# A change to a kernel

A Trainium2 kernel in Tile for eight cores. Each change is traced through the code before it is run; then its result is given, and at the end why.

## The inputs

From the reference program:

~~~python
D_MODEL = 1024
BATCH = 1
SEQ = 1024
DEPTH = 2
N_A = DEPTH // 2
N_B = DEPTH - N_A
N_HEADS = 16
HEAD_DIM = D_MODEL // N_HEADS
CONV_W = 31
FFN_DIM = 2816
FFN_CONV_W = 3
PLE_DIM = 256
Q_BLOCK = 128
LN_EPS = 1e-5
DN_ALPHA = (2.0 * DEPTH) ** 0.25
DN_BETA = (8.0 * DEPTH) ** -0.25
kernel_name = "yoco_conformer_stickbreaking_hybrid"
_drawn_inputs = setup_float32
def setup_float32(seed: int = 0) -> dict:
    key = jax.random.key(0)
    ks = jax.random.split(key, 32)
    D, F = D_MODEL, FFN_DIM
    def nrm(k, shape, scale):
        return jax.random.normal(k, shape, jnp.float32) * scale
    return {
        "x": nrm(ks[0], (BATCH, SEQ, D), 1.0),
        "p": nrm(ks[1], (DEPTH, BATCH, SEQ, PLE_DIM), 1.0),
        "a_pw1_w": nrm(ks[2], (N_A, D, 2 * D), D ** -0.5),
        "a_pw1_b": nrm(ks[3], (N_A, 2 * D), 0.02),
        "a_dw_w": nrm(ks[4], (N_A, CONV_W, D), CONV_W ** -0.5),
        "a_dw_b": nrm(ks[5], (N_A, D), 0.02),
        "a_ln_g": 1.0 + nrm(ks[6], (N_A, D), 0.02),
        "a_ln_b": nrm(ks[7], (N_A, D), 0.02),
        "a_pw2_w": nrm(ks[8], (N_A, D, D), D ** -0.5 * DN_BETA),
        "a_pw2_b": nrm(ks[9], (N_A, D), 0.02),
        "b_wq": nrm(ks[10], (N_B, D, D), D ** -0.5),
        "kv_wk": nrm(ks[11], (D, D), D ** -0.5),
        "kv_wv": nrm(ks[12], (D, D), D ** -0.5 * DN_BETA),
        "b_wo": nrm(ks[13], (N_B, D, D), D ** -0.5 * DN_BETA),
        "ln_mix_g": 1.0 + nrm(ks[14], (DEPTH, D), 0.02),
        "ln_mix_b": nrm(ks[15], (DEPTH, D), 0.02),
        "ffn_w_up": nrm(ks[16], (DEPTH, D, F), D ** -0.5),
        "ffn_w_gate": nrm(ks[17], (DEPTH, D, F), D ** -0.5),
        "ffn_conv_w": nrm(ks[18], (DEPTH, FFN_CONV_W, F), FFN_CONV_W ** -0.5),
        "ffn_conv_b": nrm(ks[19], (DEPTH, F), 0.02),
        "ffn_w_down": nrm(ks[20], (DEPTH, F, D), F ** -0.5 * DN_BETA),
        "ple_w_gate": nrm(ks[21], (DEPTH, D, D), D ** -0.5),
        "ple_w_proj": nrm(ks[22], (DEPTH, PLE_DIM, D), PLE_DIM ** -0.5 * DN_BETA),
        "ln_ffn_g": 1.0 + nrm(ks[23], (DEPTH, D), 0.02),
        "ln_ffn_b": nrm(ks[24], (DEPTH, D), 0.02),
    }
def setup_float32(seed=0):
    import zlib
    import numpy as np
    out = dict(_drawn_inputs(seed))
    spreads = {}
    factors = {'a_pw1_b': 8.0,
     'a_dw_b': 6.757,
     'a_ln_g': 62.629,
     'a_ln_b': 66.828,
     'a_pw2_b': 23.549,
     'ffn_conv_b': 8.0}
    for name, (base, spread) in spreads.items():
        noise = np.random.default_rng([zlib.crc32(name.encode()), seed]).standard_normal(out[name].shape)
        drawn = base * np.exp(spread * noise) if base else spread * noise
        out[name] = __import__('jax').numpy.asarray(drawn.astype(out[name].dtype))
    for name, factor in factors.items():
        out[name] = (out[name] * factor).astype(out[name].dtype)
    return out
def setup_inputs():
    return {k: jnp.asarray(v).astype(jnp.bfloat16) for k, v in setup_float32(0).items()}
~~~

## The kernel

This version passes the check below.

~~~python
import numpy as np
import ml_dtypes
import concourse.bass as bass
from concourse import mybir
BF = mybir.dt.bfloat16
F32 = mybir.dt.float32
F16 = mybir.dt.float16
ACTF = mybir.ActivationFunctionType
OP = mybir.AluOpType
ALPHA = float((2.0 * 2) ** 0.25)
EPS = 1e-5
MASKV = -60000.0
D = 1024
TAPS = 31
FS = 352
MW = (128, 128, 96)
def input_shard_spec():
    c8 = ("core_a", "core_b", "hbm")
    return {
        "a_dw_w": (None, None, c8),
        "a_dw_b": (None, c8),
        "b_wq": (None, None, c8),
        "kv_wk": (None, c8),
        "kv_wv": (None, c8),
        "ffn_w_up": (None, None, c8),
        "ffn_w_gate": (None, None, c8),
        "ffn_conv_w": (None, None, c8),
        "ffn_conv_b": (None, c8),
    }
def _constants():
    i = np.arange(128)
    ident = np.eye(128)
    negl = -(i[:, None] >= i[None, :]).astype(np.float64)
    negone = -np.ones((128, 128))
    mask = np.where(i[:, None] < i[None, :], 0.0, MASKV)
    mean = np.full((128, 128), 1.0 / D)
    ident2 = (i[:, None] % 64 == np.arange(64)[None, :]).astype(np.float64)
    cb = np.concatenate([ident, ident2, negl, negone, mask, mean], axis=1).astype(np.float32)
    pair = 0.5 * (i[:, None] % 64 == i[None, :] % 64)
    meanf = np.full((128, 128), 1.0 / D)
    neghalf = np.full((128, 64), -0.5)
    eps = np.concatenate([np.zeros((128, 1)), np.full((128, 1), EPS / 128)], axis=1)
    cf = np.concatenate([pair, meanf, neghalf, eps, np.ones((128, 128))], axis=1).astype(np.float32)
    return cb.astype(ml_dtypes.bfloat16), cf
def kernel(tc, ins, outs):
    nc = tc.nc
    G8 = [list(range(8))]
    out = outs[0]
    cb_np, cf_np = _constants()
    cb_d = nc.inline_tensor(cb_np, name="cst_b")
    cf_d = nc.inline_tensor(cf_np, name="cst_f")
    pid_sp = nc.sync.partition_id()
    pid_pl = nc.gpsimd.partition_id()
    with (
        tc.sbuf_pool(name="P", bufs=1) as P,
        tc.sbuf_pool(name="U", bufs=1) as U,
        tc.sbuf_pool(name="U2", bufs=1) as U2,
        tc.psum_pool(name="PS", bufs=1) as PS,
        tc.manual_schedule(),
    ):
        def big(name):
            return PS.tile([128, 2, 512], F32, name=name, tag="big", bufs=3, offset=0)
        def one(name):
            return PS.tile([128, 512], F32, name=name, tag="one", bufs=6, offset=0)
        def bank(name, i):
            return PS.tile([128, 512], F32, name=name, tag=f"b{i}", bufs=1, offset=i * 2048)
        def warm(n):
            ps = one(f"warm{len(warms)}")
            warms.append(ps)
            for k in range(n):
                nc.tensor.matmul(ps[:], pw1[:, 0, 0, :], x0T[0][:, 0, :], start=True, stop=True)
        warms = []
        def sm(name):
            return PS.tile([128, 512], F32, name=name, tag="sm", bufs=2, offset=12288)
        cb = P.tile([128, 704], BF, name="cb")
        cf = P.tile([128, 450], F32, name="cf")
        nc.sync.dma_start(out=cb[:, 0:192], in_=cb_d[:, 0:192])
        def sync_dep(ins, on):
            tc.add_manual_dep(
                ins.ins, on.ins.name, mybir.DependencyInfo(mybir.DependencyClass.Sync, mybir.DependencyReason.DATA)
            )
        bulk = []
        tick = P.tile([1, 8], F32, name="tick")
        def pace():
            return nc.gpsimd.memset(tick[:, 0:1], 0.0)
        def table(func):
            nc.scalar.activation(tick[:, 4:5], tick[:, 4:5], func)
        def load(out_ap, in_ap, after=None):
            d = nc.sync.dma_start(out=out_ap, in_=in_ap)
            if after is not None:
                sync_dep(d, after)
            if len(bulk) >= 3:
                sync_dep(d, bulk[-3])
            bulk.append(d)
        def load_xtok(h, q):
            if h == 0:
                t = U2.tile([128, 2, D], BF, name=f"xtok{h}{q}", offset=q * 4096)
            else:
                t = U.tile([128, 2, D], BF, name=f"xtok{h}{q}", offset=q * 4096)
            o = h * 512 + q * 256
            for a in range(2 if h + q == 0 else 1):
                n = 1 if h + q == 0 else 2
                nc.sync.dma_start(
                    out=t[:, a:a + n, :], in_=ins["x"][0, o + a * 128:o + (a + n) * 128, :].rearrange("(a p) d -> p a d", p=128)
                )
            return t
        x_tok = {}
        x_tok[0, 0] = load_xtok(0, 0)
        nc.vector.memset(tick[:], 0.0)
        vrow = P.tile([128, 128], BF, name="vrow")
        nc.vector.memset(vrow[:], 0.0)
        nc.scalar.dma_start(out=vrow[0:31, :], in_=ins["a_dw_w"][0])
        nc.scalar.dma_start(out=vrow[31:32, :], in_=ins["a_dw_b"][:, :])
        nc.gpsimd.dma_start(
            out=vrow[32:34, :], in_=ins["a_pw1_b"][0].rearrange("(s n) -> s n", s=2)[:, bass.ds(pid_pl * 128, 128)]
        )
        pw1 = U.tile([128, 8, 2, 128], BF, name="pw1", offset=36864)
        pw1src = ins["a_pw1_w"][0].rearrange("(k p) (s n) -> p k s n", p=128, s=2)
        x_tok[0, 1] = load_xtok(0, 1)
        for s in (1, 0):
            nc.sync.dma_start(out=pw1[:, :, s, :], in_=pw1src[:, :, s, bass.ds(pid_sp * 128, 128)])
        x_tok[1, 0] = load_xtok(1, 0)
        x_tok[1, 1] = load_xtok(1, 1)
        ident = cb[:, 0:128]
        ident2 = cb[:, 128:192]
        negl = cb[:, 192:320]
        negone = cb[:, 320:448]
        maskt = cb[:, 448:576]
        meanw = cb[:, 576:704]
        pairf = cf[:, 0:128]
        meanf = cf[:, 128:256]
        neghalf = cf[:, 256:320]
        epsf = cf[:, 320:322]
        onesf = cf[:, 322:450]
        x0T = []
        def load_xT(h):
            xT = P.tile([128, 8, 512], BF, name=f"x0T{h}", tag=f"XA{h}")
            for q in range(2):
                dst = xT[:, :, q * 256:(q + 1) * 256].rearrange("p (g k) (a t) -> p g k a t", g=2, a=2)
                pss = []
                for g in range(2):
                    ps = one(f"xtr{h}{q}{g}")
                    psb = ps[:].bitcast(BF).rearrange("p (k a t) -> p k a t", k=4, a=2)
                    pss.append(psb)
                for i in range(16):
                    g, k, a = (i // 4 % 2, i % 4, i // 8) if h + q == 0 else (i // 8, i % 4, i // 4 % 2)
                    kk = g * 4 + k
                    nc.tensor.transpose(pss[g][:, k, a, :], x_tok[h, q][:, a, kk * 128:(kk + 1) * 128], ident)
                for g in range(2):
                    psb = pss[g]
                    if g == 0:
                        last = nc.vector.tensor_copy(dst[:, g], psb)
                    else:
                        nc.scalar.copy(dst[:, g], psb)
            x0T.append(xT)
            return last
        load_xT(0)
        vT = P.tile([128, 80], F32, name="vT")
        def vtrans(rows, c0, n):
            ps = sm(f"vps{c0}")
            psb = ps[:].bitcast(BF)
            nc.tensor.transpose(psb[:, 0:128], rows[:], ident)
            nc.vector.tensor_copy(vT[:, c0:c0 + n], psb[:, 0:n])
        vtrans(vrow, 0, 34)
        dwb = vT[:, 31:32]
        ba = vT[:, 32:33]
        bg = vT[:, 33:34]
        lngT = vT[:, 58:66]
        lnbT = vT[:, 66:74]
        def cw(l, k, m):
            c = 34 + m * 6 + l * 3 + k
            return vT[0:MW[m], c:c + 1]
        def cbias(l, m):
            c = 52 + m * 2 + l
            return vT[0:MW[m], c:c + 1]
        diag = U2.tile([128, TAPS, 64], BF, name="diag", offset=8192)
        for a, b in ((0, 16), (16, TAPS)):
            nc.vector.tensor_tensor(
                diag[:, a:b, :], ident2.unsqueeze(1).to_broadcast([128, b - a, 64]),
                vT[:, a:b].unsqueeze(2).to_broadcast([128, b - a, 64]), OP.mult,
            )
        HGO = 8192 + 4096
        hg = U2.tile([128, 32 + 1024], BF, name="hg", offset=HGO)
        nc.vector.memset(hg[:, 0:32], 0.0)
        SGO = HGO + 2112
        def run(gen, n=None):
            while n is None or n > 0:
                if next(gen, done) is done:
                    return
                if n is not None:
                    n -= 1
        done = object()
        def glu(h):
            sg = U2.tile([128, 512], BF, name=f"sg{h}", tag="sg", offset=SGO)
            for s in (1, 0):
                ps = one(f"glu{h}{s}")
                for k in range(8):
                    nc.tensor.matmul(ps[:], pw1[:, k, s, :], x0T[h][:, k, :], start=(k == 0), stop=(k == 7))
                    if k == 3:
                        yield
                if s == 1:
                    nc.scalar.activation(sg[:], ps[:], ACTF.Sigmoid, bias=bg)
                yield
            nc.vector.scalar_tensor_tensor(
                hg[:, 32 + 512 * h:32 + 512 * h + 512], ps[:], ba, sg[:], op0=OP.add, op1=OP.mult
            )
        run(glu(0))
        load_xT(1)
        hsend = []
        for h in range(2):
            t = P.tile([128, 3, 512], BF, name=f"hsend{h}")
            nc.gpsimd.memset(t[96:128, 2, :], 0.0)
            hsend.append(t)
        vrow2 = P.tile([128, 128], BF, name="vrow2")
        nc.vector.memset(vrow2[:], 0.0)
        nc.gpsimd.dma_start(out=vrow2[24:32, :], in_=ins["a_ln_g"][0].rearrange("(k p) -> k p", p=128))
        nc.gpsimd.dma_start(out=vrow2[32:40, :], in_=ins["a_ln_b"][0].rearrange("(k p) -> k p", p=128))
        for m in range(3):
            r0 = m * 6
            nc.gpsimd.dma_start(
                out=vrow2[r0:r0 + 6, 0:MW[m]],
                in_=ins["ffn_conv_w"].rearrange("l k f -> (l k) f")[:, m * 128:m * 128 + MW[m]],
            )
            r1 = 18 + m * 2
            nc.gpsimd.dma_start(out=vrow2[r1:r1 + 2, 0:MW[m]], in_=ins["ffn_conv_b"][:, m * 128:m * 128 + MW[m]])
        def load_sq(name, src, tag, after=None):
            t = P.tile([128, 8, D], BF, name=name, tag=tag)
            v = src.rearrange("(k p) n -> p k n", p=128)
            for q in range(4):
                load(t[:, 2 * q:2 * q + 2, :], v[:, 2 * q:2 * q + 2, :], after if q == 0 else None)
            return t
        nc.sync.dma_start(out=cb[:, 192:704], in_=cb_d[:, 192:704])
        nc.sync.dma_start(out=cf[:], in_=cf_d[:, :])
        pw2b = U.tile([128, 512], BF, name="pw2b", offset=30720)
        for nh in range(2):
            nc.sync.dma_start(
                out=pw2b[nh * 64:nh * 64 + 64, :], in_=ins["a_pw2_b"][0, nh * 512:nh * 512 + 512].partition_broadcast(64)
            )
        xres = []
        for h in range(2):
            t = U.tile([128, 512], BF, name=f"xres{h}", offset=31744 + 1024 * h)
            for nh in range(2):
                nc.sync.dma_start(
                    out=t[nh * 64:nh * 64 + 64, :],
                    in_=ins["x"][0, bass.ds(pid_sp * 64 + h * 512, 64), nh * 512:nh * 512 + 512],
                )
            xres.append(t)
        pw2 = load_sq("pw2", ins["a_pw2_w"][0], "wsq")
        bc = {}
        def load_bc(nm):
            t = P.tile([128, 2, 512], BF, name=f"bc_{nm}")
            for nh in range(2):
                nc.sync.dma_start(
                    out=t[nh * 64:nh * 64 + 64], in_=ins[nm][:, nh * 512:nh * 512 + 512].partition_broadcast(64)
                )
            bc[nm] = t
        def load_ug(l, after=None):
            t = P.tile([128, 8, 2, FS], BF, name=f"wug{l}", tag="wug")
            for i, nm in enumerate(("ffn_w_gate", "ffn_w_up")):
                v = ins[nm][l].rearrange("(k p) f -> p k f", p=128)
                for q in range(2):
                    load(t[:, 4 * q:4 * q + 4, i, :], v[:, 4 * q:4 * q + 4, :], after if i + q == 0 else None)
            return t
        def load_plp(l, after=None):
            pj = P.tile([128, 2, D], BF, name=f"plp{l}", tag="plp")
            load(pj[:], ins["ple_w_proj"][l].rearrange("(k p) n -> p k n", p=128), after)
            return pj
        def load_wd(l, rs, after=None):
            ts = []
            for R in rs:
                t = U.tile([128, 3, D], BF, name=f"wd{l}_{R}", offset=R * 6144)
                base = R * FS
                load(
                    t[:, 0:2, :], ins["ffn_w_down"][l, base:base + 256, :].rearrange("(m p) n -> p m n", p=128),
                    after if R == rs[0] else None,
                )
                load(t[0:96, 2, :], ins["ffn_w_down"][l, base + 256:base + FS, :])
                ts.append(t)
            return ts
        load_bc("ln_mix_g")
        load_bc("ln_mix_b")
        ptok = U.tile([128, 2, 256], BF, name="ptok", offset=33792)
        for h in range(2):
            nc.sync.dma_start(
                out=ptok[h * 64:h * 64 + 64],
                in_=ins["p"][:, 0, bass.ds(pid_sp * 64 + h * 512, 64), :].rearrange("l t f -> t l f"),
            )
        r0 = []
        def make_r0():
            for h in range(2):
                t = P.tile([128, 512], F32, name=f"r0{h}", tag="r", bufs=2)
                nc.vector.scalar_tensor_tensor(t[:], xres[h][:], ALPHA, pw2b[:], op0=OP.mult, op1=OP.add)
                r0.append(t)
        convps, hc_i, xt_i, hs_i = {}, [], {}, {}
        def conv_pe(h):
            ps = [one(f"dw{h}{j}") for j in range(2)]
            convps[h] = ps
            for k in range(TAPS):
                o = 512 * h + k + 2
                j = k % 2
                for q in range(2):
                    c = q ^ j
                    nc.tensor.matmul(
                        ps[j][c * 64:c * 64 + 64, :], diag[q * 64:q * 64 + 64, k, :], hg[q * 64:q * 64 + 64, o:o + 512],
                        start=(k < 2), stop=(k >= TAPS - 2), skip_group_check=True,
                    )
                if j == 1:
                    yield
        def conv_fin(h):
            hc = P.tile([128, 512], BF, name=f"hc{h}", tag=f"asend{h}")
            ps = convps[h]
            cs = P.tile([128, 512], F32, name=f"cs{h}", tag="y", bufs=2)
            for a, b in ((64, 0), (0, 64)):
                if a == 0 or h == 1:
                    nc.scalar.activation(cs[a:a + 64], ps[1][b:b + 64, :], ACTF.Identity, bias=dwb[a:a + 64])
                else:
                    nc.vector.tensor_scalar(cs[a:a + 64], ps[1][b:b + 64, :], dwb[a:a + 64], None, OP.add)
            hc_i.append(nc.vector.tensor_tensor(hc[:], cs[:], ps[0][:], OP.add))
            return hc
        evs, sls = {}, {}
        def cln(h, src):
            pm = one(f"cm{h}")
            for k in range(8):
                nc.tensor.matmul(pm[:, 0:64], meanw, src[:, k, :], start=(k == 0), stop=(k == 7))
            mu = P.tile([128, 64], F32, name=f"cmu{h}", tag="cmu")
            nc.vector.tensor_copy(mu[:], pm[:, 0:64])
            xc = U.tile([128, 8, 64], BF, name=f"cxc{h}", tag="cxc", bufs=2, offset=40960)
            sq = U.tile([128, 8, 64], BF, name=f"csq{h}", tag="csq", offset=46080)
            mub = mu[:].unsqueeze(1).to_broadcast([128, 4, 64])
            for q in range(2):
                nc.vector.tensor_tensor(xc[:, 4 * q:4 * q + 4], src[:, 4 * q:4 * q + 4], mub, OP.subtract)
                nc.scalar.activation(sq[:, 4 * q:4 * q + 4], xc[:, 4 * q:4 * q + 4], ACTF.Square)
            yield
            pq = one(f"cq{h}")
            for k in range(8):
                nc.tensor.matmul(pq[0:64, 0:1], sq[:, k, :], meanw[:, 0:1], start=(k == 0), stop=(k == 7))
            v = P.tile([64, 1], F32, name=f"cvv{h}", tag="cvv")
            nc.vector.tensor_scalar(v[:], pq[0:64, 0:1], EPS, None, OP.add)
            rs = P.tile([64, 1], F32, name=f"crs{h}", tag="crs")
            nc.gpsimd.tensor_tensor(rs[:], v[:], neghalf[0:64, 0:1], OP.pow)
            yield
            dg = P.tile([64, 64], F32, name=f"cdg{h}", tag="cdg")
            nc.vector.tensor_scalar(dg[:], ident[0:64, 0:64], rs[:], None, OP.mult)
            pr = one(f"cr{h}")
            nc.tensor.matmul(pr[:, 0:64], onesf[0:64, :], dg[:], start=True, stop=True)
            xr = U.tile([128, 8, 64], BF, name=f"cxr{h}", tag="cxr", bufs=1, offset=43008)
            sl = U.tile([128, 8, 64], BF, name=f"csl{h}", tag="csl", bufs=2, offset=44032)
            half = lambda t, q: t[:, q * 4:q * 4 + 4]
            col4 = lambda v: v[:, 0:4].unsqueeze(2).to_broadcast([128, 4, 64])
            for q in (1, 0):
                nc.vector.tensor_tensor(
                    half(xr, q), half(xc, q), pr[:, 0:64].unsqueeze(1).to_broadcast([128, 4, 64]), OP.mult
                )
            nc.vector.tensor_tensor(half(xr, 0), half(xr, 0), col4(lngT), OP.mult)
            nc.vector.tensor_tensor(half(xr, 0), half(xr, 0), col4(lnbT), OP.add)
            for k in range(4, 8):
                nc.scalar.activation(sl[:, k, :], xr[:, k, :], ACTF.Silu, scale=lngT[:, k:k + 1], bias=lnbT[:, k:k + 1])
            nc.scalar.activation(half(sl, 0), half(xr, 0), ACTF.Silu)
            sls[h] = sl
            yield
        def tok_mm(ps, lhs, rhs, nk):
            for k in range(nk):
                for nh in range(2):
                    nc.tensor.matmul(
                        ps[nh * 64:nh * 64 + 64, :], lhs(k), rhs(k)[:, nh * 512:nh * 512 + 512],
                        start=(k == 0), stop=(k == nk - 1), skip_group_check=True,
                    )
                if k < nk - 1:
                    yield
        def tok_ln(nm, l, y, gname, bname):
            st = P.tile([128, 6], F32, name=f"st{nm}", tag="st", bufs=2)
            nc.vector.bn_stats(st[:], y[:])
            mv = P.tile([128, 2], F32, name=f"mv{nm}", tag="mv", bufs=2)
            nc.vector.bn_aggr(mv[:], st[:])
            yield
            pp = sm(f"pp{nm}")
            nc.tensor.matmul(pp[:, 0:2], onesf, epsf, start=True, stop=False)
            nc.tensor.matmul(pp[:, 0:2], pairf, mv[:], start=False, stop=True)
            dm = P.tile([128, 1], F32, name=f"dm{nm}", tag="dm", bufs=2)
            nc.vector.tensor_tensor(dm[:], mv[:, 0:1], pp[:, 0:1], OP.subtract)
            v = P.tile([128, 1], F32, name=f"v{nm}", tag="v", bufs=2)
            nc.vector.scalar_tensor_tensor(v[:], dm[:], dm[:], pp[:, 1:2], op0=OP.mult, op1=OP.add)
            rs = P.tile([128, 1], F32, name=f"rs{nm}", tag="rs", bufs=2)
            nc.gpsimd.tensor_tensor(rs[:], v[:], neghalf[:, 0:1], OP.pow)
            yg = P.tile([128, 512], F32, name=f"yg{nm}", tag="yg", bufs=2)
            nc.vector.scalar_tensor_tensor(yg[:], y[:], pp[:, 0:1], bc[gname][:, l, :], op0=OP.subtract, op1=OP.mult)
            yield
            xo = P.tile([128, 512], BF, name=f"xo{nm}", tag="xo", bufs=4)
            for q in range(2):
                nc.vector.scalar_tensor_tensor(
                    xo[:, q * 256:q * 256 + 256], yg[:, q * 256:q * 256 + 256], rs[:],
                    bc[bname][:, l, q * 256:q * 256 + 256], op0=OP.mult, op1=OP.add,
                )
            xos[nm] = xo
            yield
        xos = {}
        def to_T(nm, xo, h):
            ps = sm(f"tr{nm}")
            psb = ps[:].bitcast(BF)[:, 0:512].rearrange("p (f a t) -> p f a t", f=4, a=2)
            for f in range(4):
                nc.tensor.transpose(psb[:, f].rearrange("p a t -> p (a t)"), xo[:, f * 128:(f + 1) * 128], ident)
            xt = P.tile([128, 8, 64], BF, name=f"xt{nm}", tag=f"xt{h}")
            dst = xt[:].rearrange("p (a f) t -> p f a t", a=2)
            xt_i[nm] = nc.vector.tensor_copy(dst, psb)
            return xt
        def allgather(cc, sem, dst, src):
            inc = cc.remote_dma_broadcast_einops(dst[:], src[:], remote_sem=sem, repeat="R p k t -> S p k (R t)")
            cc.wait_inc(sem, inc, acquire=[dst[:]])
        def a2a(cc, sem, dst, src):
            inc = cc.remote_dma_broadcast_einops(
                dst[:], src[:], remote_sem=sem, rearrange="R p (S t) -> S p R t", sizes={"t": 64}
            )
            cc.wait_inc(sem, inc, acquire=[dst[:]])
        pend, hold, wtl = [], [False], [None]
        def tails(l, eng, wug):
            t = P.tile([128, 8, 192], BF, name=f"wtl{l}", tag="wtl")
            for o, n, c in ((0, 64, 256), (128, 32, 320)):
                dst = t[:, :, o:o + 2 * n].rearrange("p k (s c) -> p k s c", s=2)
                (eng.copy if eng is nc.scalar else eng.tensor_copy)(dst, wug[:, :, :, c:c + n])
            wtl[0] = t
        def flush(n=99):
            while pend and n > 0:
                pend.pop(0)()
                n -= 1
        def col(l, h, XT, wug, Gt):
            c0 = 2 + 512 * h
            def conv(m, M):
                t = [
                    U2.tile([128, 512], BF, name=f"t{j}_{l}{h}{m}", tag=f"t{j}", bufs=2, offset=6400 + 2048 * j)
                    for j in range(4)
                ]
                nc.scalar.activation(
                    t[0][0:M], Gt[0:M, m, c0 - 2:c0 + 510], ACTF.Identity, scale=cw(l, 0, m), bias=cbias(l, m)
                )
                for j in (1, 2):
                    nc.vector.scalar_tensor_tensor(
                        t[j][0:M], Gt[0:M, m, c0 - 2 + j:c0 + 510 + j], cw(l, j, m), t[j - 1][0:M],
                        op0=OP.mult, op1=OP.add,
                    )
                return t
            def silu(t, M):
                nc.scalar.activation(t[3][0:M], t[2][0:M], ACTF.Silu)
                return t[3][0:M]
            def whole(m):
                ps = [one(f"ug{l}{h}{m}{s}") for s in range(2)]
                t = []
                for s in range(2):
                    for k in range(8):
                        if k % 4 == 0 and not hold[0]:
                            flush()
                        nc.tensor.matmul(
                            ps[s][:], wug[:, k, s, m * 128:m * 128 + 128], XT[:, k, :], start=(k == 0), stop=(k == 7)
                        )
                        if k == 3 or k == 7 and s == 0:
                            yield
                def first():
                    nc.scalar.copy(Gt[:, m, c0:c0 + 512], ps[0][:])
                    t.extend(conv(m, 128))
                def second():
                    hs_i[l, h] = nc.vector.tensor_tensor(hsend[h][:, m, :], silu(t, 128), ps[1][:], OP.mult)
                pend.append(first)
                pend.extend(later)
                later[:] = [second]
            def rest():
                p4, p5 = one(f"ug{l}{h}4"), one(f"ug{l}{h}5")
                up = U2.tile([128, 512], BF, name=f"tu_{l}{h}", tag="t4", bufs=1, offset=14592)
                t = []
                if not hold[0]:
                    flush()
                for k in range(4):
                    for q in range(2):
                        nc.tensor.matmul(
                            p5[q * 64:q * 64 + 64, :], wtl[0][:, k + 4 * q, 128:192], XT[:, k + 4 * q, :],
                            start=(k == 0), stop=(k == 3), skip_group_check=True,
                        )
                yield
                for k in range(8):
                    if k % 4 == 0 and not hold[0]:
                        flush()
                    nc.tensor.matmul(p4[:], wtl[0][:, k, 0:128], XT[:, k, :], start=(k == 0), stop=(k == 7))
                    if k == 3:
                        yield
                def first():
                    nc.scalar.copy(Gt[0:64, 2, c0:c0 + 512], p4[0:64])
                    tm = [P.tile([128, 512], F32, name=f"tm{j}_{l}{h}", tag="tm", bufs=3) for j in range(2)]
                    for j in range(2):
                        nc.scalar.copy(tm[j][64:96], p5[32 * j:32 * j + 32])
                    nc.scalar.copy(up[0:64], p4[64:128])
                    nc.vector.tensor_tensor(Gt[64:96, 2, c0:c0 + 512], tm[0][64:96], p5[64:96], OP.add)
                    nc.vector.tensor_tensor(up[64:96], tm[1][64:96], p5[96:128], OP.add)
                def conv_rest():
                    t.extend(conv(2, 96))
                def second():
                    nc.vector.tensor_tensor(hsend[h][0:96, 2, :], silu(t, 96), up[0:96], OP.mult)
                pend.extend([first, conv_rest])
                later.append(second)
            later = []
            yield from rest()
            yield
            yield from whole(0)
            yield
            yield from whole(1)
            pend.extend(later)
            flush()
            yield
        def make_G(l):
            Gt = U2.tile([128, 3, 1028], BF, name=f"G{l}", offset=0)
            nc.vector.memset(Gt[:, :, 0:2], 0.0)
            return Gt
        def a2a_h(cc, sem, HT, h):
            inc = cc.remote_dma_broadcast_einops(
                HT[:].rearrange("p r m t -> p (r m) t"), hsend[h][:], remote_sem=sem,
                rearrange="R p m (S t) -> S p (R m) t", sizes={"t": 64},
            )
            cc.wait_inc(sem, inc, acquire=[HT[:]])
        pT = P.tile([128, 2, 2, 128], BF, name="pT")
        def make_pT():
            for l in range(2):
                ps = sm(f"pT{l}")
                psb = ps[:].bitcast(BF)[:, 0:256].rearrange("p (k t) -> p k t", k=2)
                for k in range(2):
                    nc.tensor.transpose(psb[:, k, :], ptok[:, l, k * 128:(k + 1) * 128], ident)
                nc.vector.tensor_copy(pT[:, l], psb)
        def ple_r(l, h, plg, plp):
            ps, pp = one(f"ple{l}{h}g"), one(f"ple{l}{h}p")
            yield from tok_mm(pp[:], lambda k: pT[:, l, k, h * 64:h * 64 + 64], lambda k: plp[:, k, :], 2)
            yield
            xa = P.tile([128, 512], F32, name=f"xa{l}{h}", tag="xa", bufs=2)
            nc.gpsimd.tensor_scalar(xa[:], xo[h][:], ALPHA, None, OP.mult)
            yield from tok_mm(ps[:], lambda k: xT[h][:, k, :], lambda k: plg[:, k, :], 8)
            yield
            th = P.tile([128, 512], F32, name=f"th{l}{h}", tag="th")
            nc.scalar.activation(th[:], ps[:], ACTF.Tanh, scale=0.5)
            nc.vector.scalar_tensor_tensor(th[:], th[:], 1.0, pp[:], op0=OP.add, op1=OP.mult)
            rr = P.tile([128, 512], F32, name=f"r{l}{h}", tag="r", bufs=2)
            nc.vector.scalar_tensor_tensor(rr[:], th[:], 0.5, xa[:], op0=OP.mult, op1=OP.add)
            r[h] = rr
        dnps = {}
        def down(l, h, HT, wd):
            ps = one(f"dn{l}{h}")
            for R in range(8):
                for m in range(3):
                    M = MW[m]
                    for nh in range(2):
                        nc.tensor.matmul(
                            ps[nh * 64:nh * 64 + 64, :], HT[0:M, R, m, :], wd[R][0:M, m, nh * 512:nh * 512 + 512],
                            start=(R == 0 and m == 0), stop=(R == 7 and m == 2), skip_group_check=True,
                        )
                if R < 7:
                    yield
            nm = "bd"[l] + str(h)
            add_res(nm, r[h], ps[:], h)
            ln[h] = tok_ln(nm, l, y[h], "ln_ffn_g", "ln_ffn_b")
            next(ln[h])
        def add_res(nm, r, ps, h):
            t = P.tile([128, 512], F32, name=f"y{nm}", tag="y", bufs=2)
            nc.vector.tensor_tensor(t[:], r[:], ps, OP.add)
            y[h] = t
        def mix(l, h, lhs, w, resid):
            ps = sm(f"mx{l}{h}")[:]
            o = 4 if l == 0 else 0
            yield from tok_mm(ps, lambda k: lhs((k + o) % 8), lambda k: w[:, (k + o) % 8, :], 8)
            nm = "ac"[l] + str(h)
            add_res(nm, resid[:], ps, h)
            ln[h] = tok_ln(nm, l, y[h], "ln_mix_g", "ln_mix_b")
            next(ln[h])
        def mid_ln(h):
            next(ln[h])
        def fin_ln(nm, h):
            next(ln[h])
            xo[h] = xos[nm]
        def gather(nm, h, sem, dst):
            xT[h] = to_T(nm, xo[h], h)
            allgather(cc, sem, dst, xT[h])
        xT, xo, r, ln, y = {}, {}, {}, {}, {}
        C1 = [P.tile([128, 8, 64], BF, name=f"C1{h}", tag=f"C{h}") for h in range(2)]
        X1 = [P.tile([128, 8, 512], BF, name=f"X1{h}", tag=f"XB{h}") for h in range(2)]
        with tc.collective(replica_groups=G8, shared_outs=[t[:] for t in C1 + X1], sems=4) as cc:
            s = cc.sems
            make_r0()
            run(conv_pe(0))
            hc = conv_fin(0)
            a2a(cc, s[0], C1[0], hc)
            plg = load_sq("plg0", ins["ple_w_gate"][0], "plg", after=pace())
            plp = load_plp(0)
            wug = load_ug(0)
            g = glu(1)
            run(g, 4)
            gc = cln(0, C1[0])
            next(gc)
            run(g)
            warm(6)
            g = conv_pe(1)
            run(g, 2)
            vtrans(vrow2, 34, 40)
            next(gc)
            run(g, 4)
            next(gc)
            run(g, 2)
            run(mix(0, 0, lambda k: sls[0][:, k, :], pw2, r0[0]))
            run(g)
            mid_ln(0)
            warm(7)
            fin_ln("a0", 0)
            hc = conv_fin(1)
            a2a(cc, s[1], C1[1], hc)
            gather("a0", 0, s[2], X1[0])
            wd = load_wd(0, range(3), after=pace())
            make_pT()
            tails(0, nc.scalar, wug)
            gp = ple_r(0, 0, plg, plp)
            gc = cln(1, C1[1])
            run(gp, 4)
            next(gc)
            run(gp, 6)
            next(gc)
            Gt = make_G(0)
            g = col(0, 0, X1[0], wug, Gt)
            hold[0] = True
            run(g, 1)
            next(gc)
            run(gp)
            run(g, 2)
            flush(1)
            run(g, 1)
            run(mix(0, 1, lambda k: sls[1][:, k, :], pw2, r0[1]))
            run(g, 2)
            mid_ln(1)
            fin_ln("a1", 1)
            run(g, 1)
            gp = ple_r(0, 1, plg, plp)
            run(gp, 2)
            gather("a1", 1, s[3], X1[1])
            hold[0] = False
            wd = wd + load_wd(0, range(3, 8), after=pace())
            load_bc("ln_ffn_g")
            load_bc("ln_ffn_b")
        HT = [P.tile([128, 8, 3, 64], BF, name=f"HT0{h}", tag=f"HT{h}") for h in range(2)]
        X2 = [P.tile([128, 8, 512], BF, name=f"X2{h}", tag=f"XA{h}") for h in range(2)]
        with tc.collective(replica_groups=G8, shared_outs=[t[:] for t in HT + X2], sems=4) as cc:
            s = cc.sems
            run(g)
            a2a_h(cc, s[0], HT[0], 0)
            run(col(0, 1, X1[1], wug, Gt))
            a2a_h(cc, s[1], HT[1], 1)
            sent = pace()
            wqkv = []
            for i, src in enumerate((ins["b_wq"][0], ins["kv_wk"], ins["kv_wv"])):
                t = P.tile([128, 8, 128], BF, name=f"wqkv{i}", tag="tm", bufs=3)
                load(t[:], src.rearrange("(k p) n -> p k n", p=128), sent)
                wqkv.append(t)
            run(down(0, 0, HT[0], wd))
            run(gp, 5)
            mid_ln(0)
            fin_ln("b0", 0)
            g = down(0, 1, HT[1], wd)
            run(gp, 3)
            run(g, 2)
            gather("b0", 0, s[2], X2[0])
            run(gp)
            wo = load_sq("wo", ins["b_wo"][0], "wsq", after=pace())
            run(g)
            uo = [0]
            def ut(shape, dt, name):
                n = int(np.prod(shape[1:])) * mybir.dt.size(dt)
                t = U.tile(shape, dt, name=name, offset=uo[0])
                uo[0] += (n + 63) // 64 * 64
                return t
            QT = ut([128, 1024], BF, "QT")
            KT = ut([128, 1024], BF, "KT")
            V = ut([128, 8, 128], BF, "V")
            SPB = uo[0]
            SB = SPB + 3 * 2048
            AB = SB + 2 * 2048
            WB = AB + 3 * 2048
            WB0 = WB + 8 * 2048
            def qk(h):
                for i in range(2):
                    ps = one(f"qk{h}{i}") if h == 0 else bank(f"qk{h}{i}", 4 + i)
                    for k in range(8):
                        nc.tensor.matmul(ps[:], wqkv[i][:, k, :], X2[h][:, k, :], start=(k == 0), stop=(k == 7))
                        if k in (1, 3, 5):
                            yield
                    o = (QT, KT)[i][:, 512 * h:512 * h + 512]
                    if h == 0:
                        nc.scalar.activation(o, ps[:], ACTF.Copy, scale=0.125 if i == 0 else 1.0)
                    elif i == 0:
                        nc.vector.tensor_scalar(o, ps[:], 0.125, None, OP.mult)
                    else:
                        nc.vector.tensor_copy(o, ps[:])
                    yield
            def vv(h):
                ps = sm(f"v{h}")
                for j in range(4):
                    for k in range(8):
                        nc.tensor.matmul(
                            ps[:, j * 128:(j + 1) * 128], X2[h][:, k, j * 128:(j + 1) * 128], wqkv[2][:, k, :],
                            start=(k == 0), stop=(k == 7),
                        )
                    if j < 3:
                        yield
                nc.vector.tensor_copy(V[:, 4 * h:4 * h + 4, :].rearrange("p a b -> p (a b)"), ps[:])
            Ws = {}
            def attn_sp(h):
                nj = 4 * (h + 1)
                zs, sps = {}, {}
                S = [None]
                def z_step(J):
                    c0 = max(0, 128 * J - 512 * h)
                    z = big(f"z{h}{J}")
                    for e in range(2):
                        nc.tensor.matmul(
                            z[:, e, c0:512], KT[e * 64:e * 64 + 64, J * 128:(J + 1) * 128],
                            QT[e * 64:e * 64 + 64, 512 * h + c0:512 * h + 512], start=True, stop=False,
                            skip_group_check=True,
                        )
                    if 128 * J >= 512 * h:
                        for e in range(2):
                            nc.tensor.matmul(z[:, e, c0:c0 + 128], ident, maskt, start=False, stop=False, skip_group_check=True)
                    sp = U.tile([128, 2, 512], BF, name=f"sp{h}{J}", tag="sp", bufs=3, offset=SPB)
                    nc.scalar.activation(sp[:, :, c0:512], z[:, :, c0:512], ACTF.Softplus)
                    zs[J], sps[J] = z, sp
                def n_step(J):
                    c0 = max(0, 128 * J - 512 * h)
                    N = 512 - c0
                    diagb = 128 * J >= 512 * h
                    cs = c0 + 128 if diagb else c0
                    z, sp = zs[J], sps[J]
                    Sp = S[0]
                    for e in range(2):
                        nc.tensor.matmul(z[:, e, c0:512], negl, sp[:, e, c0:512], start=False, stop=Sp is None, skip_group_check=True)
                    if Sp is not None:
                        for e in range(2):
                            nc.tensor.matmul(z[:, e, cs:512], negone, Sp[:, e, cs:512], start=False, stop=True, skip_group_check=True)
                    if J > 0:
                        Sn = U.tile([128, 2, 512], BF, name=f"S{h}{J}", tag="S", bufs=2, offset=SB)
                        if Sp is None:
                            nc.vector.tensor_copy(Sn[:, :, c0:512], sp[:, :, c0:512])
                        else:
                            if diagb:
                                nc.vector.tensor_copy(Sn[:, :, c0:cs], sp[:, :, c0:cs])
                            nc.vector.tensor_tensor(Sn[:, :, cs:512], Sp[:, :, cs:512], sp[:, :, cs:512], OP.add)
                        S[0] = Sn
                    if J < 2:
                        Ws[h, J] = z[:, :, c0:512]
                        return lambda: None
                    if h == 0:
                        W = U.tile([128, 2, N], F16, name=f"W{h}{J}", offset=WB0 + 512 * (3 - J) * (4 - J) // 2)
                    else:
                        W = U.tile([128, 2, N], F16, name=f"W{h}{J}", offset=WB + J * 2048)
                    Ws[h, J] = W[:]
                    nc.vector.tensor_copy(W[:, 0, :], z[:, 0, c0:512])
                    if h == 0 and J == 2:
                        nc.vector.tensor_copy(W[:, 1, :], z[:, 1, c0:512])
                        return lambda: table(ACTF.Exp)
                    def late():
                        if J == 2:
                            table(ACTF.Exp)
                        nc.scalar.copy(W[:, 1, :], z[:, 1, c0:512])
                    return late
                z_step(nj - 1)
                z_step(nj - 2)
                yield
                for J in range(nj - 1, -1, -1):
                    late = n_step(J)
                    if J >= 2:
                        z_step(J - 2)
                    late()
                    yield
            at, at_i = {}, []
            def attn_av(h):
                nj = 4 * (h + 1)
                av = sm(f"av{h}")
                for J in range(nj):
                    c0 = max(0, 128 * J - 512 * h)
                    a = U.tile([128, 2, 512], BF, name=f"a{h}{J}", tag="a", bufs=3, offset=AB)
                    nc.scalar.activation(a[:, :, c0:512], Ws[h, J], ACTF.Exp)
                    for e in range(2):
                        nc.tensor.matmul(
                            av[e * 64:e * 64 + 64, c0:512], V[:, J, e * 64:e * 64 + 64], a[:, e, c0:512],
                            start=(J == 0), stop=(J == nj - 1), skip_group_check=True,
                        )
                    yield
                o = P.tile([128, 512], BF, name=f"at{h}", tag=f"asend{h}")
                at_i.append(nc.vector.tensor_copy(o[:], av[:]))
                at[h] = o
            def mix1(h):
                xa = P.tile([128, 512], F32, name=f"xm{h}", tag="xa", bufs=2)
                nc.gpsimd.tensor_scalar(xa[:], xo[h][:], ALPHA, None, OP.mult)
                return mix(1, h, lambda k: C2[h][:, k, :], wo, xa)
            g = qk(0)
            table(ACTF.Softplus)
            run(g, 3)
            mid_ln(1)
            run(g)
            fin_ln("b1", 1)
            gs = attn_sp(0)
            gv = vv(0)
            gather("b1", 1, s[3], X2[1])
            wug = load_ug(1, after=pace())
        C2 = [P.tile([128, 8, 64], BF, name=f"C2{h}", tag=f"C{h}") for h in range(2)]
        X3 = [P.tile([128, 8, 512], BF, name=f"X3{h}", tag=f"XB{h}") for h in range(2)]
        with tc.collective(replica_groups=G8, shared_outs=[t[:] for t in C2 + X3], sems=4) as cc:
            s = cc.sems
            run(gv, 1)
            next(gs)
            run(gv, 1)
            next(gs)
            run(gv, 1)
            next(gs)
            run(gv)
            run(gs)
            g = qk(1)
            run(g, 4)
            ga = attn_av(0)
            run(ga, 1)
            run(g)
            run(ga)
            a2a(cc, s[0], C2[0], at[0])
            plg = load_sq("plg1", ins["ple_w_gate"][1], "plg", after=at_i[0])
            plp = load_plp(1)
            tails(1, nc.gpsimd, wug)
            gs = attn_sp(1)
            gm = mix1(0)
            gv = vv(1)
            next(gs)
            next(gs)
            for _ in range(4):
                next(gs)
                run(gm, 2)
            next(gs)
            next(gs)
            mid_ln(0)
            run(gv, 1)
            next(gs)
            fin_ln("c0", 0)
            run(gv, 1)
            run(gs)
            run(gv, 1)
            gather("c0", 0, s[2], X3[0])
            run(gv)
            ga = attn_av(1)
            gp = ple_r(1, 0, plg, plp)
            for _ in range(4):
                run(ga, 1)
                run(gp, 2)
            Gt = make_G(1)
            g = col(1, 0, X3[0], wug, Gt)
            hold[0] = True
            run(gp, 2)
            run(ga, 1)
            run(g, 1)
            run(ga)
            a2a(cc, s[1], C2[1], at[1])
            wd = load_wd(1, range(8), after=pace())
            run(gp)
            run(g, 2)
            flush(1)
            run(g, 1)
            table(ACTF.Silu)
            run(mix1(1))
            run(g, 2)
            mid_ln(1)
            fin_ln("c1", 1)
            run(g, 2)
            gather("c1", 1, s[3], X3[1])
            hold[0] = False
        HT = [P.tile([128, 8, 3, 64], BF, name=f"HT1{h}", tag=f"HT{h}") for h in range(2)]
        OUT = [P.tile([128, 8, 512], BF, name=f"OUT{h}", tag=t) for h, t in ((0, "XA0"), (1, "XA1"), (2, "XB0"))]
        with tc.collective(replica_groups=G8, shared_outs=[t[:] for t in HT + OUT], sems=5) as cc:
            s = cc.sems
            def store(eng, dst, h, f0, n):
                for nh in range(2):
                    c = nh * 512 + f0
                    eng.dma_start(
                        out=out[0, h * 512:(h + 1) * 512, c:c + n].rearrange("(r t) f -> t r f", t=64),
                        in_=dst[nh * 64:nh * 64 + 64, :, 0:n],
                    )
            def finish_whole(h):
                inc = cc.remote_dma_broadcast_einops(OUT[h][:], xo[h][:], remote_sem=s[2], repeat="R p f -> S p R f")
                cc.wait_inc(s[2], inc, acquire=[OUT[h][:]])
                store(nc.sync, OUT[h], h, 0, 512)
            def finish_split(h):
                incs = []
                for q in range(2):
                    incs.append(cc.remote_dma_broadcast_einops(
                        OUT[1 + q][:, :, 0:256], xo[h][:, q * 256:q * 256 + 256], remote_sem=s[3 + q],
                        repeat="R p f -> S p R f",
                    ))
                for q in range(2):
                    cc.wait_inc(s[3 + q], incs[q], acquire=[OUT[1 + q][:, :, 0:256]])
                    store((nc.sync, nc.scalar)[q], OUT[1 + q], h, q * 256, 256)
            run(g)
            a2a_h(cc, s[0], HT[0], 0)
            run(ple_r(1, 1, plg, plp))
            run(col(1, 1, X3[1], wug, Gt))
            a2a_h(cc, s[1], HT[1], 1)
            run(down(1, 0, HT[0], wd))
            g = down(1, 1, HT[1], wd)
            run(g, 2)
            mid_ln(0)
            fin_ln("d0", 0)
            finish_whole(0)
            run(g)
            mid_ln(1)
            fin_ln("d1", 1)
            finish_split(1)
~~~

## The check

Each version is built for the chip and then run in the instruction-level simulator with its race detector on. The run must end, and the outputs must be finite and agree with the reference within bounds. A version can fail by a data race, a semaphore race, a deadlock, NaN or inf, wrong values, a read of memory that it has not written, or a refusal by the build. The simulator fills memory that was never written with NaN and refuses most reads of bytes that still belong to an earlier tile. Tile gives a tile its slot at its first write; tiles of one tag take their slots in the order in which the code first writes them, while other ready work may be reordered; a deadlock over slots is found when the kernel is built.

## Change 1, to the kernel above

~~~diff
--- before.py
+++ after.py
@@ -2,6 +2,7 @@
 import ml_dtypes
 import concourse.bass as bass
 from concourse import mybir
+from concourse.replica_groups import CoreAddress, get_dma_mask_from_physical, logical_to_physical_core_id
 BF = mybir.dt.bfloat16
 F32 = mybir.dt.float32
 F16 = mybir.dt.float16
@@ -876,20 +877,28 @@
                         out=out[0, h * 512:(h + 1) * 512, c:c + n].rearrange("(r t) f -> t r f", t=64),
                         in_=dst[nh * 64:nh * 64 + 64, :, 0:n],
                     )
+            def to_rank0(sem, dst, src, eng, h, f0, n):
+                for arm in tc.SwitchCoreId([mybir.EngineType.Pool, mybir.EngineType.SP, mybir.EngineType.Activation]):
+                    first = arm.logical - arm.logical % 8
+                    phys = [logical_to_physical_core_id(first + r, arm.node_id_4) for r in range(8)]
+                    masks = [get_dma_mask_from_physical(phys[r], phys[0]) for r in range(1, 8)]
+                    me = arm.logical % 8
+                    if me:
+                        to = CoreAddress.from_physical(phys[0])
+                        cc.remote_dma(
+                            dst[:, me, :], src, remote_sem=sem, pid=to.pnc, routing_id=to.rid, dma_engine_mask=masks[me - 1]
+                        )
+                    else:
+                        nc.gpsimd.tensor_copy(dst[:, 0, :], src)
+                        cc.wait_inc(sem, sum(m.bit_count() for m in masks), acquire=[dst])
+                        store(eng, dst, h, f0, n)
             def finish_whole(h):
-                inc = cc.remote_dma_broadcast_einops(OUT[h][:], xo[h][:], remote_sem=s[2], repeat="R p f -> S p R f")
-                cc.wait_inc(s[2], inc, acquire=[OUT[h][:]])
-                store(nc.sync, OUT[h], h, 0, 512)
+                to_rank0(s[2], OUT[h][:], xo[h][:], nc.sync, h, 0, 512)
             def finish_split(h):
-                incs = []
                 for q in range(2):
-                    incs.append(cc.remote_dma_broadcast_einops(
-                        OUT[1 + q][:, :, 0:256], xo[h][:, q * 256:q * 256 + 256], remote_sem=s[3 + q],
-                        repeat="R p f -> S p R f",
-                    ))
-                for q in range(2):
-                    cc.wait_inc(s[3 + q], incs[q], acquire=[OUT[1 + q][:, :, 0:256]])
-                    store((nc.sync, nc.scalar)[q], OUT[1 + q], h, q * 256, 256)
+                    to_rank0(
+                        s[3 + q], OUT[1 + q][:, :, 0:256], xo[h][:, q * 256:q * 256 + 256], (nc.sync, nc.scalar)[q], h, q * 256, 256
+                    )
             run(g)
             a2a_h(cc, s[0], HT[0], 0)
             run(ple_r(1, 1, plg, plp))
~~~

### Trace

1. Hunks in order.
 - Import: adds `CoreAddress`, `get_dma_mask_from_physical` and `logical_to_physical_core_id`; no memory is touched.
 - `to_rank0`: new; per-core arms over Pool, SP and Activation; ranks 1 to 7 send `src` into `dst[:, me, :]`; rank 0 copies its own slice, waits on `sem` and stores.
 - `finish_whole`: the broadcast on s[2], its wait and the store on every core are replaced by one call on OUT[0].
 - `finish_split`: two broadcasts on s[3], s[4] followed by two waits become two calls in sequence, on OUT[1] and OUT[2], columns 0:256.

2. Shapes. OUT[h] is [128, 8, 512] BF. For the whole case, `src` is xo[0], [128, 512], and `dst[:, me, :]` is [128, 512]. For the split case, `src` is `xo[h][:, q*256:q*256+256]`, [128, 256], and `dst` is `OUT[1 + q][:, :, 0:256]`, so `dst[:, me, :]` is [128, 256]. Both sides match. `store` takes `dst[nh*64:nh*64+64, :, 0:n]` with n = 512 or 256, which is the full free extent of the AP passed. Slicing an AP is already done elsewhere in the kernel, so passing `OUT[h][:]` suits it.

3. Output index. Slot r must hold tokens h*512 + r*64 to +63. Each core computes the tokens at `pid_sp * 64 + h * 512`, and rank me writes slot me. The store uses `"(r t) f -> t r f", t=64`. With me = 0 the local copy fills slot 0; with me = 3, slot 3 lands at tokens 192..255; with me = 7, slot 7 lands at 448..511. Partition half nh holds feature half nh, and c = nh*512 + f0. The split gives f0 = 0 and 256, so all 1024 columns are covered. The layout is the one the removed `"R p f -> S p R f"` produced.

4. Does every byte of `dst` have a writer before rank 0 stores? Slots 1..7 come from seven `remote_dma` calls; slot 0 comes from `nc.gpsimd.tensor_copy(dst[:, 0, :], src)`. Source and destination are SBUF, both BF; the Trainium skill lists `tensor_copy` among the GPSIMD memory operations, and its PSUM ban is not engaged. The copy reads xo, written on DVE by `scalar_tensor_tensor`; this is a tracked local read after write. The store reads slot 0 through the same tile, so its dependency on the copy is tracked as well. The seven remote writes are disjoint from slot 0.

5. Semaphore amounts. `masks` has entries for r = 1..7, at index r - 1. Sender me uses `masks[me - 1]`, which is r = me: me = 1 gives index 0, me = 4 index 3, me = 7 index 6. Rank 0 waits for `sum(m.bit_count() for m in masks)` over the same seven masks. Each selected engine posting one increment makes the sum exactly the full count, in line with the Trainium skill's account that participating engines each post +1 after their own data and that only the full count means all data landed. No intermediate value is waited on. The inner body of `remote_dma` is left out.

6. Can different increments meet one wait? s[0] and s[1] serve HT; s[2] only OUT[0]; s[3] only OUT[1]; s[4] only OUT[2]. `sems=5` covers indices 0..4. Each semaphore on rank 0 receives one batch, and the other ranks receive none on s[2..4] and wait on none. No semaphore serves two payloads.

7. Removed waits. Ranks 1..7 lose the waits on s[2..4] and their stores. What later read on those ranks used OUT? Only `store`, which is now inside the `else` arm. Nothing there reads unwritten OUT. The remaining question is whether their DRAM `out` is inspected; see step 10.

8. May a remote write land in rank 0's OUT while an earlier tile lives there? OUT[0], OUT[1] and OUT[2] reuse tags XA0, XA1 and XB0. X2 is read by `qk` and `vv`; X3[0] in XB0 is read by `col(1, 0, ...)`, whose tail runs as `run(g)` inside this collective. OUT is still named in `shared_outs=[t[:] for t in HT + OUT]`, which governed the same reuse for broadcasts. By data flow, a send of xo d1 needs HT[1] from every rank, and rank 0's `a2a_h(..., 1)` follows its col work. For d0, HT[0] from rank 0 needs hsend[0], produced after the X3[0] matmuls through `pend` and `flush`. So XB0, used only for d1, is written long after its old readers.

9. Deadlock? Rank 0 blocks in its arm at `finish_whole(0)` until seven senders have sent d0. A sender needs HT[0] from all ranks, including rank 0's `a2a_h(cc, s[0], HT[0], 0)`, which precedes. Both HT sends, s[1] included, are issued before the switch, so no sender awaits anything rank 0 still holds behind its wait. In `finish_split` rank 0 waits s[3] before reaching s[4]; senders go q = 0 then q = 1 without waiting for rank 0, so the order is consistent. Later Pool work on rank 0, the `pow` for d1, depends only on its own DVE result and on HT[1]. The engines used in the arms, Pool for the copy, SP or Activation for the stores, are in the `SwitchCoreId` list. No cycle closes.

10. Is `out` complete? Only rank 0 writes it, in full. Before, eight cores each stored all of it with the same values. Whether the comparison reads one core's copy or all eight is not shown; `input_shard_spec` names only inputs. No printed line demands every copy, so no failure follows from this, but it carries the largest remaining risk, together with the builder's treatment of an arm holding the only acquire.

11. Source lifetime. xo has bufs=4 and the d0 and d1 tiles are the last of that tag: c0, c1, d0, d1 hold four slots. Nothing overwrites a source still being sent.

12. Weighing: shapes, indices, masks, counts and slot reuse all close. The riskiest new access is rank 0's store of the remote slots, closed by `cc.wait_inc(sem, sum(m.bit_count() for m in masks), acquire=[dst])`. The forecast is a pass, with doubt on the unwritten copies of `out` on ranks 1 to 7.

Verdict before the run: it passes the check (chance of passing: 70 in 100).

### Result

The version passed the check.

## Why change 1 passed

A near version read memory that it had not written, or went out of bounds:

~~~text
concourse.bass_interp.WorkerFailure: Worker process crashed during simulation: 2 (exit code 1), 3 (exit code 1), 4 (exit code 1), 5 (exit code 1), 6 (exit code 1), 7 (exit code 1), 8 (exit code 1)
Worker 2 raised RuntimeError: Attempt to read data for sbuf tensor OUT0_1708 (id: 246) accessed memory that's potentially conflicting with
- X20_800 (line 640, id: 100)
(The other workers' errors are in this exception's `raised`, and on stderr.)
~~~

From that version to this one:

~~~diff
--- before.py
+++ after.py
@@ -878,6 +878,6 @@
                         in_=dst[nh * 64:nh * 64 + 64, :, 0:n],
                     )
-            def to_rank0(sem, dst, src):
-                for arm in tc.SwitchCoreId([mybir.EngineType.Pool]):
+            def to_rank0(sem, dst, src, eng, h, f0, n):
+                for arm in tc.SwitchCoreId([mybir.EngineType.Pool, mybir.EngineType.SP, mybir.EngineType.Activation]):
                     first = arm.logical - arm.logical % 8
                     phys = [logical_to_physical_core_id(first + r, arm.node_id_4) for r in range(8)]
@@ -890,14 +890,14 @@
                         )
                     else:
+                        nc.gpsimd.tensor_copy(dst[:, 0, :], src)
                         cc.wait_inc(sem, sum(m.bit_count() for m in masks), acquire=[dst])
+                        store(eng, dst, h, f0, n)
             def finish_whole(h):
-                nc.gpsimd.tensor_copy(OUT[h][:, 0, :], xo[h][:])
-                to_rank0(s[2], OUT[h][:], xo[h][:])
-                store(nc.sync, OUT[h], h, 0, 512)
+                to_rank0(s[2], OUT[h][:], xo[h][:], nc.sync, h, 0, 512)
             def finish_split(h):
                 for q in range(2):
-                    nc.gpsimd.tensor_copy(OUT[1 + q][:, 0, 0:256], xo[h][:, q * 256:q * 256 + 256])
-                    to_rank0(s[3 + q], OUT[1 + q][:, :, 0:256], xo[h][:, q * 256:q * 256 + 256])
-                    store((nc.sync, nc.scalar)[q], OUT[1 + q], h, q * 256, 256)
+                    to_rank0(
+                        s[3 + q], OUT[1 + q][:, :, 0:256], xo[h][:, q * 256:q * 256 + 256], (nc.sync, nc.scalar)[q], h, q * 256, 256
+                    )
             run(g)
             a2a_h(cc, s[0], HT[0], 0)
~~~

The weakest place is the read of OUT on ranks 1 to 7. `to_rank0` makes each of them send its slice to rank 0, so nothing arrives in their own OUT. The rule that decides it comes from the code and the message: the simulator refuses most reads on a core of bytes not written there under the present tile, a DMA's source such as this store's included.

In the near version `store(nc.sync, OUT[h], h, 0, 512)` stood after the switch, so every core ran it. On ranks 1 to 7 only slot 0 had been filled, by `tensor_copy(OUT[h][:, 0, :], xo[h][:])`; slots 1 to 7 still held X2[0], the earlier tile of tag XA0. The message fits: OUT0 conflicts with X20 in worker 2. Workers 3 to 8 crashed as well, with their errors not printed, and worker 1 (likely rank 0) is not among them. It names no instruction, but the store is the only printed line that reads OUT0. The wait in the rank 0 arm could not help: the join pads the other arms' count, which supplies no data.

Here the copy and `store(eng, dst, h, f0, n)` stand in the `else` arm. Only rank 0 reads OUT, after seven remote slices and its own copy fill all eight slots, and `acquire=[dst]` makes that store wait for the summed mask bits. SP and Activation joined the switch list along with the store; the smaller list with the store inside was not run.

On a chip. No chip run of this version is shown, and a pass in the simulator leaves that open.

The trace in hindsight. Step 7 decided it: the only later read of OUT is `store`, now inside the `else` arm, and step 4 accounts for all eight slots on rank 0. Step 9 is false in "Rank 0 blocks in its arm at `finish_whole(0)`" and "rank 0 waits s[3] before reaching s[4]": `cc.wait_inc` executes nothing by default and holds no engine; accesses to `dst` wait, so its store does. The no-deadlock finding stands. Step 6 is false in "wait on none": the join pads s[2..4] on ranks 1 to 7 up to rank 0's count, and the end of the kernel waits for every announced count; the padding meets that wait there, so nothing hangs.

The result settles step 10's doubt: the check needs no copy of `out` from ranks 1 to 7, and accepts an arm holding the only acquire. Step 5's one increment per mask bit rested on `remote_dma`, which is not printed.

To carry over. When a broadcast becomes a send to one core, check that every read of the receive buffer moves into that core's arm; a read left after the join runs on cores whose buffer nobody filled.
